# A change to a kernel

A Trainium2 kernel in raw Bass. Each change is traced through the code before it is run; then its result is given, and at the end why.

## The inputs

From the reference program:

~~~python
D_MODEL = 1024
BATCH = 1
SEQ = 1024
DEPTH = 1
DEC_BATCH = 8
DEC_SEQ = 8
PAST_LEN = 2048
PAGE_SIZE = 128
D_SSM = D_MODEL // 2
SSM_GROUP = 16
N_SSM_GROUPS = D_SSM // SSM_GROUP
SSM_STATE = 64
D_ATT = D_MODEL - D_SSM
HEAD_DIM = 64
N_HEADS = D_ATT // HEAD_DIM
N_KV_HEADS = 4
Q_PER_KV = N_HEADS // N_KV_HEADS
N_IDX_HEADS = 4
IDX_DIM = 64
TOPK_KEYS = 256
Q_BLOCK = 128
N_EXPERTS = 64
TOP_K_EXPERTS = 6
D_EXPERT = 256
ROUTED_SCALE = 2.5
MOE_BLOCK = 128
ALPHA = (2 * DEPTH) ** 0.25
BETA = (8 * DEPTH) ** -0.25
LN_EPS = 1e-5
DT_MIN = 1e-3
DT_MAX = 1e-1
IN_SIZES = (D_SSM, N_HEADS * HEAD_DIM, N_KV_HEADS * HEAD_DIM, N_KV_HEADS * HEAD_DIM,
            N_IDX_HEADS * IDX_DIM, IDX_DIM, N_IDX_HEADS)
kernel_name = 'hymba_s5_dsa_moe_decode_step'
~~~

The reference program's inputs, by name, type and shape:

~~~text
x_prompt: float32 [1, 1024, 1024]
x_sample: float32 [8, 8, 1024]
c_prompt: float32 [1, 1024]
c_sample: float32 [8, 1024]
cache_k: float32 [1, 160, 128, 4, 64]
cache_v: float32 [1, 160, 128, 4, 64]
cache_kidx: float32 [1, 160, 128, 64]
state_ssm_re: float32 [1, 8, 32, 64]
state_ssm_im: float32 [1, 8, 32, 64]
page_table: int32 [8, 16]
w_ada: float32 [1, 1024, 6144]
b_ada: float32 [1, 6144]
w_in: float32 [1, 1024, 1860]
ssm_a_re: float32 [1, 32, 64]
ssm_a_im: float32 [1, 32, 64]
ssm_log_dt: float32 [1, 32]
ssm_b_re: float32 [1, 32, 64, 16]
ssm_b_im: float32 [1, 32, 64, 16]
ssm_c_re: float32 [1, 32, 16, 64]
ssm_c_im: float32 [1, 32, 16, 64]
ssm_d: float32 [1, 512]
w_glu: float32 [1, 512, 512]
b_glu: float32 [1, 512]
g_ssm_out: float32 [1, 512]
g_att_out: float32 [1, 512]
w_out: float32 [1, 1024, 1024]
ln1_g: float32 [1, 1024]
ln1_b: float32 [1, 1024]
w_router: float32 [1, 1024, 64]
b_router: float32 [1, 64]
w_e1: float32 [1, 64, 1024, 256]
w_e3: float32 [1, 64, 1024, 256]
w_e2: float32 [1, 64, 256, 1024]
w_s1: float32 [1, 1024, 256]
w_s3: float32 [1, 1024, 256]
w_s2: float32 [1, 256, 1024]
ln2_g: float32 [1, 1024]
ln2_b: float32 [1, 1024]
~~~

## The kernel

This version passes the check below. Parts that the changes do not touch are left out, as marked.

~~~python
from contextlib import ExitStack
import numpy as np
import concourse.bass as bass
from concourse import mybir
from concourse.alu_op_type import AluOpType as ALU
ACT = mybir.ActivationFunctionType
F32 = mybir.dt.float32
BF16 = mybir.dt.bfloat16
I32 = mybir.dt.int32
U16 = mybir.dt.uint16
AX = mybir.AxisListType.X
P = 128
D = 1024
KD = D // P
SEQ = 1024
NB, NT = 8, 8
NS = NB * NT
TOK = SEQ + NS
TILES = SEQ // P
D_SSM = 512
GROUPS, GCH, STATES = 32, 16, 64
PAIRS = GROUPS // 2
# ... lines 23 to 25 left out
HEADS, KVH, HD = 8, 4, 64
IH, IDX = 4, 64
TOPK = 256
PAST, PAGE = 2048, 128
PAGES = PAST // PAGE
KEYS = PAST + NT
EXPERTS, TOPE, FE = 64, 6, 256
# ... lines 33 to 35 left out
C_U, C_Q, C_K, C_QI, C_V, C_KI, C_WI, C_END = 0, 512, 1024, 1280, 1536, 1792, 1856, 1860
FROM_V, FROM_QI = 1280, 1536
VK = C_END - C_V
SH1, SC1, G1, SH2, SC2, G2 = (i * D for i in range(6))
SUB = 64
LANES, QUEUES = P // SUB, 6
TRIOS = QUEUES // LANES
# ... lines 43 to 52 left out
def new_sem(nc, name):
    HELD.append(nc.alloc_semaphore(name))
    return HELD[-1]
# ... lines 56 to 59 left out
class Chain:
    def __init__(self, sem):
        self.sem, self.n = sem, 0
    def did(self, ins):
        self.n += 1
        ins.then_inc(self.sem, 1)
        return self.n
def make_constants(nc, cst):
    with ExitStack() as ctx:
        made = new_sem(nc, "constants_made")
        block = ctx.enter_context(nc.Block())
        @block.gpsimd
        def _(pool):
            nc.gpsimd.memset(cst["ident"][:], 0.0).then_inc(made, 1)
            nc.gpsimd.memset(cst["ones"][:], 1.0).then_inc(made, 1)
            nc.gpsimd.memset(cst["before"][:], 1.0).then_inc(made, 1)
            pool.wait_ge(made, 3)
            nc.gpsimd.affine_select(out=cst["ident"][:], in_=cst["ident"][:], pattern=[[-1, P]],
                                    compare_op=ALU.not_equal, fill=1.0, base=0,
                                    channel_multiplier=1).then_inc(made, 1)
            nc.gpsimd.affine_select(out=cst["before"][:], in_=cst["before"][:], pattern=[[1, P]],
# ... lines 81 to 89 stand in the diff
            return ctx.enter_context(nc.sbuf_tensor(name, shape, dt))
        def sem(name):
# ... lines 92 to 114 stand in the diff
                    sp.dma_start(xt[:, t % XR], a["x_prompt"][0].rearrange("(c s) d -> s c d", s=LC)[t]
                                 ).then_inc(x_land[t % XR], 16)
                else:
                    sp.dma_start(xt[0:NS, t % XR], a["x_sample"].rearrange("b t d -> (b t) d")
                                 ).then_inc(x_land[t % XR], 16)
            sp.dma_start(c_rows[0:1], a["c_prompt"]).then_inc(c_in, 16)
            sp.dma_start(c_rows[1:NR], a["c_sample"]).then_inc(c_in, 16)
            sp.dma_start(z["ar"][:], a["ssm_a_re"][0].rearrange("(m g) p -> m (g p)", g=2)).then_inc(z["landed"], 16)
            sp.dma_start(z["ai"][:], a["ssm_a_im"][0].rearrange("(m g) p -> m (g p)", g=2)).then_inc(z["landed"], 16)
            sp.dma_start(z["ldt"][:], a["ssm_log_dt"][0].rearrange("(m g) -> m g", g=2)).then_inc(z["landed"], 16)
# ... lines 125 to 138 stand in the diff
            sp.wait_ge(x_ps, 2 * (TILES - XR) + 2)
# ... lines 140 to 151 stand in the diff
            def read_x(g):
                t, c = divmod(g, 2)
                act.wait_ge(x_ps, g + 1)
                if t < TILES:
                    nc.scalar.copy(hT[:, 4 * c:4 * c + 4, t:SEQ:LC],
                                   psum[:, 4 + g % XB, :].rearrange("p (j q) -> p j q", j=4)).then_inc(x_read, 1)
# ... lines 158 to 162 left out
            for g in range(4):
                read_x(g)
            act.wait_ge(z["sin_in"], 1)
            nc.scalar.activation(z["w3"][:], z["w1"][:], ACT.Sin)
# ... lines 167 to 175 stand in the diff
            nc.vector.memset(cT[:], 0.0).then_inc(cT_sb, 1)
            dve.wait_ge(silu_done, 1)
            nc.vector.tensor_tensor(c_sig[:], c_sig[:], c_rows[:], ALU.mult).then_inc(silu_done, 1)
            dve.wait_ge(cT_ps, 1)
            dve.wait_ge(cT_sb, 1)
# ... lines 181 to 192 stand in the diff
                src = psum[rows, bank, 0:KD * NR].rearrange("p (k r) -> p k r", k=KD)
                if l < 2:
                    nc.vector.tensor_copy(modT[rows, 0], src)
                else:
                    nc.vector.tensor_scalar(modT[rows, 1], src, 1.0, None, ALU.add)
        @block.tensor
        def _(pe):
# ... lines 200 to 210 stand in the diff
                for c in range(2 if t < TILES else 1):
                    g = 2 * t + c
                    if g >= XB:
                        pe.wait_ge(x_read, g - XB + 1)
                    bank = psum[:, 4 + g % XB]
# ... lines 216 to 218 left out
                    else:
                        for k in range(KD):
                            mm = pe.transpose(bank[:, k * NS:(k + 1) * NS], xt[0:NS, t % XR, k:D:KD],
                                              ident[0:NS, 0:NS])
                    mm.then_inc(x_ps, 1)
            pe.wait_ge(silu_done, 2)
            for k in range(KD):
# ... lines 226 to 261 stand in the diff
        groups = []
        for s in range(LC):
            groups += [("u", s, 0)]
        cuts = [(0, 384), (384, 736), (736, TOK)]
        for name, n in (("q", 4), ("k", 2), ("qi", 2)):
# ... lines 267 to 269 left out
        groups += [("us", 0, 0), ("vk", TILES, 0)]
        groups += [("vk", t, 0) for t in range(TILES)]
        groups += [("krow", t, 0) for t in range(TILES + 1)]
        groups += [("ki", t, 0) for t in range(0, TILES + 1, 4)]
# ... lines 274 to 279 stand in the diff
        M, H = PAIRS, CH // 2
# ... lines 281 to 292 stand in the diff
            done(nc.gpsimd.tensor_copy(rsq[:, 0, 1], cf[:, ROW_AT[6]]))
            n, cur = 1, 0
            while n < H:
                nar = [P, M, n]
                er, ei = (rsq[:, cur, i].unsqueeze(2).broadcast_to(nar) for i in range(2))
# ... lines 298 to 308 left out
                tt(new_d, c, d, ALU.mult)
                done(tt(rt[:, 1, :, 0], d, c, ALU.mult))
                tt(new_c, new_c, rt[:, 0, :, 0], ALU.subtract)
                done(tt(new_d, new_d, rt[:, 1, :, 0], ALU.add))
# ... lines 313 to 319 stand in the diff
                out = act_t["u"][:, :, i, :]
                return copy(out, bank.rearrange("p (g j) -> p g j", g=GROUPS)).then_inc(done, 1)
            if kind == "us":
                return copy(act_t["us"][NS:, :], bank[NS:, :]).then_inc(done, 1)
            if kind in ("q", "k", "qi"):
                dst = act_t[kind + "T"]
                out = dst[:, i, c[0]:c[1]]
                return copy(out, bank[:, 0:c[1] - c[0]]).then_inc(done, 1)
            if kind == "ki":
                n = min(4 * P, TOK - i * P)
                return copy(act_t["kiT"][:, 0, i * P:i * P + n], bank[:, 0:n]).then_inc(done, 1)
            n = tokens(i)[1]
            dst, width = {"vk": (vk, VK), "krow": (krow, KVH * HD)}[kind]
            return copy(dst[0:n, i, :], bank[0:n, 0:width]).then_inc(done, 1)
        @block.vector
        def _(dve):
# ... lines 336 to 341 left out
                                    ).then_inc(hs_mid, 1)
            dve.wait_ge(hs_mid, 1)
            nc.vector.tensor_tensor(hs, hs, modT[:, 0, :, 1:].unsqueeze(3).broadcast_to(shape), ALU.add
                                    ).then_inc(h_dve, 1)
# ... lines 346 to 360 stand in the diff
                nc.scalar.activation(hT[:, k, 0:SEQ], hT[:, k, 0:SEQ], ACT.Identity, bias=modT[:, 0, k, 0:1],
                                     scale=modT[:, 1, k, 0:1]).then_inc(h_act, 1)
            for g in range(1, len(groups), 2):
                act.wait_ge(ps_full, g + 1)
# ... lines 365 to 387 stand in the diff
                        vs = pe.matmul(rows[:, 0:VK], both[:, k], w[:, k, C_V:C_END], **flags)
                    us.then_inc(ps_full, 1)
                    vs.then_inc(ps_full, 1)
                    continue
                if (kind, i) == ("vk", TILES):
                    continue
                if kind == "krow":
                    first, n = tokens(i)
                    if i == 0:
                        wait_read(pe, max(j for j, x in enumerate(groups) if x[0] == "k"))
# ... lines 398 to 402 left out
                if kind == "ki":
                    if i == 0:
                        wait_read(pe, max(j for j, x in enumerate(groups) if x[0] == "vk"))
# ... lines 406 to 413 left out
                for k in range(KD):
                    flags = dict(start=(k == 0), stop=(k == KD - 1))
                    if g == 0:
                        pe.wait_ge(h_dve if k < H_DVE else h_act, k + 1 if k < H_DVE else k + 1 - H_DVE)
                    if kind == "u":
                        mm = pe.matmul(bank, hT[:, k, i:SEQ:LC], w[:, k, C_U:C_Q], **flags)
                    elif kind == "vk":
# ... lines 421 to 439 stand in the diff
    M = PAIRS
    PR, PI, FR, FI, R8, C8, S8 = ROW_AT
    ar, ai, ldt, dt, mag, ang, rows, ei, w1, w2, w3, w4, e1, e2, e3 = (z[n] for n in (
        "ar", "ai", "ldt", "dt", "mag", "ang", "rows", "ei", "w1", "w2", "w3", "w4", "e1", "e2", "e3"))
    def seq(ins):
        dve.wait_ge(chain.sem, chain.did(ins))
    def tt(out, x, y, op):
        seq(nc.vector.tensor_tensor(out, x, y, op))
    def ts(out, x, s1, s2, op0, op1=ALU.bypass):
        if s2 is None:
            seq(nc.vector.tensor_scalar(out, x, s1, None, op0))
        else:
            seq(nc.vector.tensor_scalar(out, x, s1, s2, op0, op1))
# ... lines 453 to 466 left out
    def cmul(orr, oi, xr, xi, yr, yi, t1):
        tt(orr, xr, yr, ALU.mult)
        tt(t1, xi, yi, ALU.mult)
        tt(orr, orr, t1, ALU.subtract)
        tt(oi, xr, yi, ALU.mult)
        tt(t1, xi, yr, ALU.mult)
        tt(oi, oi, t1, ALU.add)
# ... lines 474 to 491 left out
    nc.vector.tensor_scalar(w2[:], w2[:], float(np.pi / 2), None, ALU.add).then_inc(z["sin_in"], 1)
# ... lines 493 to 496 left out
    nc.vector.tensor_copy(rows[:, C8], w4[:])
    seq(nc.vector.tensor_copy(rows[:, S8], w3[:]))
    for _ in range(3):
# ... lines 500 to 505 stand in the diff
    tt(rows[:, PI + 1], ang[:], w3[:], ALU.mult)
    for n in range(2, LC + 1):
        h = n // 2
        cmul(rows[:, PR + n], rows[:, PI + n], rows[:, PR + h], rows[:, PI + h],
             rows[:, PR + n - h], rows[:, PI + n - h], e1[:])
    tt(e1[:], ar[:], ar[:], ALU.mult)
# ... lines 512 to 518 stand in the diff
    tt(e1[:], e1[:], e2[:], ALU.add)
    tt(rows[:, FR], e1[:], e3[:], ALU.mult)
    tt(e1[:], ni, ar[:], ALU.mult)
    tt(e2[:], w1[:], ai[:], ALU.mult)
    tt(e1[:], e1[:], e2[:], ALU.subtract)
    nc.vector.tensor_tensor(rows[:, FI], e1[:], e3[:], ALU.mult).then_inc(z["made"], 1)
def ssm_tables_phase(nc, cst, psum, a, o, t, s):
    M = PAIRS
    with ExitStack() as ctx:
        def sb(name, shape, dt=F32):
            return ctx.enter_context(nc.sbuf_tensor(name, shape, dt))
        def sem(name):
            return new_sem(nc, name)
        cf = s["cf"]
# ... lines 533 to 539 left out
        cT = sb("c_T", [P, 2, M, GCH])
# ... lines 541 to 558 left out
        chain = Chain(sem("ssm_chain"))
        block = ctx.enter_context(nc.Block())
# ... lines 561 to 586 left out
        def _(pool):
            nc.gpsimd.memset(shift[:], 0.0).then_inc(shift_made, 1)
            pool.wait_ge(shift_made, 1)
            nc.gpsimd.affine_select(out=shift[:], in_=shift[:], pattern=[[-1, shift.shape[1]]],
                                    compare_op=ALU.not_equal, fill=1.0, base=0,
                                    channel_multiplier=1).then_inc(shift_made, 1)
            pool.wait_ge(d_land, 16)
            nc.gpsimd.affine_select(out=dmat[:], in_=dmat[:], pattern=[[0, GROUPS], [-1, GCH]],
                                    compare_op=ALU.is_equal, fill=0.0, base=-(LC - 1) * GCH,
                                    channel_multiplier=1).then_inc(dmat_made, 1)
# ... lines 597 to 623 left out
        def _(dve):
            def seq(ins):
                dve.wait_ge(chain.sem, chain.did(ins))
            def tt(out, x, y, op):
                seq(nc.vector.tensor_tensor(out, x, y, op))
            def cmul(*products):
                for orr, oi, xr, xi, yr, yi, t1, t2 in products:
                    nc.vector.tensor_tensor(orr, xr, yr, ALU.mult)
                    nc.vector.tensor_tensor(t1, xi, yi, ALU.mult)
                    nc.vector.tensor_tensor(oi, xr, yi, ALU.mult)
                    last = nc.vector.tensor_tensor(t2, xi, yr, ALU.mult)
                seq(last)
                for orr, oi, _, _, _, _, t1, t2 in products:
                    nc.vector.tensor_tensor(orr, orr, t1, ALU.subtract)
                    last = nc.vector.tensor_tensor(oi, oi, t2, ALU.add)
                seq(last)
            PR, PI, FR, FI, R8, C8, S8 = ROW_AT
            rot, low, half = s["rot"], t["rot_low"], CH // 2
            levels = half.bit_length() - 1
            er, ei = (rsq[:, levels % 2, i].unsqueeze(2).broadcast_to([P, M, half]) for i in range(2))
# ... lines 644 to 730 left out
def ssm_scan_phase(nc, cst, psum, a, o, scr, t, s):
    M, QM = PAIRS, 4
    with ExitStack() as ctx:
        def sb(name, shape, dt=F32):
            return ctx.enter_context(nc.sbuf_tensor(name, shape, dt))
        def sem(name):
            return new_sem(nc, name)
# ... lines 738 to 746 left out
        ROUNDS, COLS = PAIRS // 4, 32
# ... lines 748 to 752 left out
        chain = Chain(sem("scan_chain"))
        block = ctx.enter_context(nc.Block())
# ... lines 755 to 762 left out
        def _(sp):
            for i, n in enumerate(("state_ssm_re", "state_ssm_im")):
                sp.dma_start(h0[:, i], a[n][0].rearrange("b (m g) p -> (b m) (g p)", g=2)).then_inc(h0_land, 16)
            for j in range(4):
                sp.wait_ge(ys_read, 2 * j + 2)
                sp.dma_start(scr["ys"].rearrange("(b t) (q j r) -> j b t q r", t=NT, j=4, r=2 * GCH)[j],
                             ys[COLS * j:COLS * j + NB].rearrange("p (t q r) -> p t q r", t=NT, r=2 * GCH)
                             ).then_inc(fin_out, 16)
            sp.wait_ge(fin_read, 1)
            states_out(sp, 0)
            sp.wait_ge(fin_out, 16 * 8)
        @block.vector
        def _(dve):
            def seq(ins):
                dve.wait_ge(chain.sem, chain.did(ins))
            def tt(out, x, z, op):
                seq(nc.vector.tensor_tensor(out, x, z, op))
# ... lines 780 to 832 left out
        def _(act):
# ... lines 834 to 838 left out
            for j in range(4):
                own = slice(COLS * j, COLS * j + NB)
# ... lines 841 to 915 left out
def index_phase(nc, cst, psum, a, t, x):
    TURN, SETS = 4, NB // 4
    with ExitStack() as ctx:
        def sb(name, shape, dt=F32):
            return ctx.enter_context(nc.sbuf_tensor(name, shape, dt))
        def sem(name):
            return new_sem(nc, name)
# ... lines 923 to 934 left out
        qi = sb("qi", [P, NB, IH, NT])
# ... lines 936 to 952 left out
        chain = Chain(sem("index_chain"))
# ... lines 954 to 957 left out
        first = sum(1 for ch in chunks if ch[0] in EARLY)
        sign_order = [(i, b) for half in range(2) for b in range(16 * half, 16 * half + 16) for i in SIGNED]
        per_batch = len(sign_order) // NB
        block = ctx.enter_context(nc.Block())
        @block.sync
        def _(sp):
            for r in range(8):
                sp.dma_start(pt[r:P:8], a["page_table"].rearrange("b j -> j b"),
                             allow_slow_non_contiguous=True).then_inc(pt_land, 16)
            for h in range(IH):
                for half in range(2):
                    sp.dma_start(qib[64 * half:64 * half + 64, h],
                                 t["qiT"][64 * (h % 2):64 * (h % 2) + 64, h // 2, SEQ:TOK]).then_inc(qib_land, 16)
# ... lines 971 to 976 left out
                    nc.gpsimd.tensor_scalar(dw[:, i % 2, h], cst["ident"][:], wis[:, i, h:h + 1], None, ALU.mult
                                            ).then_inc(dw_made, 1)
# ... lines 979 to 1072 left out
        def _(dve):
            def seq(ins):
                dve.wait_ge(chain.sem, chain.did(ins))
            def weigh(n):
                i, c0, c1 = chunks[n]
                acc = psc[:, score_off(i) + c0:score_off(i) + c1]
                for h in range(IH):
                    dve.wait_ge(r_made, 2 * n + h // 2 + 1)
                    if h == 0:
                        ins = nc.vector.tensor_scalar(acc, relu[:, 0, 0:c1 - c0], wis[:, i, 0:1], None, ALU.mult)
                    else:
                        dve.wait_ge(r_used, IH * n + h)
                        ins = nc.vector.scalar_tensor_tensor(acc, relu[:, h, 0:c1 - c0], wis[:, i, h:h + 1], acc,
# ... lines 1086 to 1232 left out
        self.nc, self.dve, self.chain, self.k, self.regions = nc, dve, chain, k, regions
        self.g = len(regions)
    def seq(self, ins):
        self.dve.wait_ge(self.chain.sem, self.chain.did(ins))
    def prepare(self, r):
        nc, k = self.nc, self.k
        rows, src, first, n, _ = self.regions[r]
# ... lines 1240 to 1256 left out
        for r, (rows, _, first, n, _) in enumerate(self.regions):
# ... lines 1258 to 1269 left out
        for r, (rows, _, first, n, _) in enumerate(self.regions):
# ... lines 1271 to 1276 left out
        nc, k, seq = self.nc, self.k, self.seq
        rows, _, first, n, out = self.regions[r]
# ... lines 1279 to 1285 left out
        seq(nc.vector.scalar_tensor_tensor(s_, l, tl, s_, ALU.is_gt, ALU.add, accum_out=cnt))
# ... lines 1287 to 1297 left out
        rows, _, _, n, _ = self.regions[0]
# ... lines 1299 to 1302 left out
        nc, k, seq = self.nc, self.k, self.seq
        rows, _, first, n, _ = self.regions[0]
# ... lines 1305 to 1314 left out
        rows = self.regions[0][0]
# ... lines 1316 to 1321 left out
    return g | {n: new_sem(nc, name + "_" + n) for n in ("keys_ready", "counted", "compared", "stepped")}
# ... lines 1323 to 1327 left out
    nc.scalar.activation(junk, src, ACT.Sign, bias=g["nb"][:, b % 2:b % 2 + 1], accum_out=g["sum"][:]
                         ).then_inc(g["counted"], 1)
# ... lines 1330 to 1338 left out
    n, at = (i + 1) * P, sum((j + 1) * P for j in EARLY + SIGNED if j < i)
# ... lines 1340 to 1342 left out
    regions, at = [], 0
# ... lines 1344 to 1350 left out
    def sb(name, shape, dt=F32):
        return ctx.enter_context(nc.sbuf_tensor(name, shape, dt))
# ... lines 1353 to 1364 left out
    RING = 4
# ... lines 1366 to 1368 left out
        def sb(name, shape, dt=F32):
            return ctx.enter_context(nc.sbuf_tensor(name, shape, dt))
        def sem(name):
            return new_sem(nc, name)
# ... lines 1373 to 1381 left out
        chain = Chain(sem("search_chain"))
        block = ctx.enter_context(nc.Block())
        @block.gpsimd
        def _(pool):
            for b in range(32):
                sign_step(nc, pool, keys, b)
# ... lines 1388 to 1541 left out
        def sb(name, shape, dt=F32):
            return ctx.enter_context(nc.sbuf_tensor(name, shape, dt))
        def sem(name):
            return new_sem(nc, name)
# ... lines 1546 to 1555 left out
        both, own = sb("both", [P, LN, KVH]), sb("own", [P, KVH])
# ... lines 1557 to 1566 left out
        chain = Chain(sem("sample_chain"))
        block = ctx.enter_context(nc.Block())
# ... lines 1569 to 1602 left out
        def _(sp):
            for b in range(NB):
                sp.dma_start(vn[:, b], t["v"][b * NT:(b + 1) * NT, TILES]).then_inc(vn_land, 16)
            for s in range(TWOS):
                sp.wait_ge(o_made, s + 1)
                for l in range(LN):
                    b = LN * s + l
                    sp.dma_start(scr["os"][b * NT:(b + 1) * NT].rearrange("t (h d) -> h t d", h=HEADS),
                                 os_[l * HT:(l + 1) * HT, s % 2]).then_inc(o_out[s % 2], 16)
            for i in range(2):
                sp.wait_ge(o_out[i], 16 * NB // 2)
# ... lines 1614 to 1634 left out
            def seq(ins):
                dve.wait_ge(chain.sem, chain.did(ins))
# ... lines 1637 to 1645 left out
            nc.vector.tensor_copy(rep[:], cst["ident"][0:NS, 0:NS].rearrange("r (b t) -> r b t", b=NB)
                                  .unsqueeze(2).broadcast_to([NS, NB, HEADS, NT])).then_inc(setup, 1)
# ... lines 1648 to 1801 left out
        def sb(name, shape, dt=F32):
            return ctx.enter_context(nc.sbuf_tensor(name, shape, dt))
        def sem(name):
            return new_sem(nc, name)
# ... lines 1806 to 1819 left out
        block = ctx.enter_context(nc.Block())
# ... lines 1821 to 1850 left out
        def _(sp):
            sp.dma_start(yss[:], scr["ys"]).then_inc(ys_land, 16)
            sp.dma_start(att[0:NS, TILES], scr["os"]).then_inc(os_land, 16)
            sp.dma_start(wg[:], a["w_glu"][0].rearrange("(p k) n -> p k n", k=KH)).then_inc(wg_land, 16)
            sp.dma_start(bg[:], a["b_glu"][0].partition_broadcast(P)).then_inc(wg_land, 16)
            sp.dma_start(gcol[:, 0], a["g_ssm_out"][0].rearrange("(p k) -> p k", k=KH)).then_inc(wg_land, 16)
            sp.dma_start(gcol[:, 1], a["g_att_out"][0].rearrange("(p k) -> p k", k=KH)).then_inc(wg_land, 16)
            load_out(sp, a, scr, w_next)
# ... lines 1859 to 1951 left out
def out_phase(nc, cst, psum, a, scr, mixT, aff, w, w_next):
    NTL = TILES + 1
    with ExitStack() as ctx:
        def sb(name, shape, dt=F32):
            return ctx.enter_context(nc.sbuf_tensor(name, shape, dt))
        def sem(name):
            return new_sem(nc, name)
# ... lines 1959 to 1961 left out
        xr = sb("xr", [P, 2, D])
# ... lines 1963 to 1980 left out
        chain = Chain(sem("out_chain"))
        block = ctx.enter_context(nc.Block())
        CHUNKS = ((0, 4), (4, 8), (8, 9))
# ... lines 1984 to 2033 left out
        def _(pool):
            nc.gpsimd.memset(zero[:], 0.0).then_inc(zero_made, 1)
            pool.wait_ge(mod_land, 16 * OUT_LOADS)
            for i in range(NTL):
                s = i // TILES
                pool.wait_ge(xhat, i + 1)
                if i >= 2:
                    pool.wait_ge(x1_out[i % 2], 16 * (i // 2))
                nc.gpsimd.tensor_tensor(part(i, x1), part(i, xr), lg[s], ALU.mult).then_inc(x1_made, 1)
                pool.wait_ge(x1_made, 2 * i + 1)
                nc.gpsimd.tensor_tensor(part(i, x1), part(i, x1), lb[s], ALU.add).then_inc(x1_made, 1)
# ... lines 2045 to 2093 left out
            def seq(ins):
                dve.wait_ge(chain.sem, chain.did(ins))
            dve.wait_ge(mod_land, 16 * OUT_LOADS)
            nc.vector.tensor_tensor(pair[:, 0], cst["ident"][:, 0:NS], cst["ident"][:, NS:], ALU.add)
            nc.vector.tensor_tensor(pair[:, 1], cst["ident"][:, 0:NS], cst["ident"][:, NS:], ALU.add
                                    ).then_inc(pair_made, 1)
# ... lines 2100 to 2140 left out
        def _(pe):
# ... lines 2142 to 2207 left out
            both = pair[:].rearrange("p a b -> p (a b)")
# ... lines 2209 to 2239 left out
        self.at, self.end = start, end
# ... lines 2241 to 2256 left out
def route_phase(nc, cst, psum, a, scr, mixT, aff, r, w_shared):
    NTL = TILES + 1
    NE = NTL * EXPERTS
    with ExitStack() as ctx:
        def sb(name, shape, dt=F32):
            return ctx.enter_context(nc.sbuf_tensor(name, shape, dt))
        def sem(name):
            return new_sem(nc, name)
        w13, w2, br = w_shared["w13"], w_shared["w2"], w_shared["br"]
# ... lines 2266 to 2281 left out
        rows, row_at, step_at = sb("r_rows", [P, P]), sb("row_at", [P, TOPE, NTL]), sb("step_at", [P, TOPE, NTL])
# ... lines 2283 to 2312 left out
        chain = Chain(sem("route_chain"))
        block = ctx.enter_context(nc.Block())
        @block.sync
        def _(sp):
            def fetch(rank):
                e = sp.value_load(tab[0:1, T_EXP + rank:T_EXP + rank + 1], min_val=0, max_val=EXPERTS - 1)
                fetch_up(sp, a, r["wx"], e, rank, wx_land[rank % 2])
                fetch_down(sp, a, r["wx"], e, rank, w2_land[rank % 2])
            sp.wait_ge(tab_made, 1)
            for rank in range(PRE):
                if rank >= 1:
                    sp.wait_ge(wx_land[(rank - 1) % 2], 32 * ((rank + 1) // 2))
                    sp.wait_ge(w2_land[(rank - 1) % 2], 16 * ((rank + 1) // 2))
                fetch(rank)
# ... lines 2327 to 2381 left out
            def seq(ins):
                dve.wait_ge(chain.sem, chain.did(ins))
# ... lines 2384 to 2593 left out
        def _(pe):
            def up(i):
# ... lines 2596 to 2598 left out
                for k in range(KD):
# ... lines 2600 to 2603 left out
                    for l in range(2):
                        own = w13[:, k].rearrange("p (j f l) -> p l j f", j=2, l=2)[:, l]
# ... lines 2606 to 2667 left out
def expert_phase(nc, cst, psum, a, scr, r, w_next):
    UNROLL, RING = 2 * TRIOS, 3
    with ExitStack() as ctx:
        def sb(name, shape, dt=F32):
            return ctx.enter_context(nc.sbuf_tensor(name, shape, dt))
        def sem(name):
            return new_sem(nc, name)
        wx, w_land, w2_land, tab = r["wx"], r["wx_land"], r["w2_land"], r["tab"]
        hg_rest = sb("hg", [P, RING - 1, D])
        hg = [r["rows0"][:]] + [hg_rest[:, j] for j in range(RING - 1)]
        hT = sb("hT_x", [P, 2, KD, P])
# ... lines 2679 to 2681 left out
        spare, seed = sb("spare_x", [P, 2]), sb("seed_x", [P, 4])
# ... lines 2683 to 2688 left out
        block = ctx.enter_context(nc.Block())
# ... lines 2690 to 2819 left out
        def _(pe):
# ... lines 2821 to 2852 left out
            def body(b, j, turn, n):
# ... lines 2854 to 2869 left out
                for c in range(2):
                    for k in range(2):
                        for l, at in enumerate(lanes):
                            w2 = wx[:, LANES * (j % TRIOS) + l, 2 * KD * FE:].rearrange("p (k n) -> p k n", k=2)
# ... lines 2874 to 2880 left out
def final_buffers(nc, ctx):
    def sb(name, width):
        return ctx.enter_context(nc.sbuf_tensor(name, [P, width], F32))
# ... lines 2884 to 2886 left out
def load_final(sp, a, scr, w):
    sp.dma_start(w["x1_first"][:], scr["x1"][0:P]).then_inc(w["land"], 16)
    for name, whole in (("g2", scr["mod"][0, G2:G2 + D]), ("lg", a["ln2_g"][0]), ("lb", a["ln2_b"][0])):
        sp.dma_start(w[name][0][:], whole.partition_broadcast(P)).then_inc(w["land"], 16)
        for c in range(2):
            own = w[name][1][c * NS:(c + 1) * NS]
# ... lines 2893 to 2897 left out
def final_phase(nc, cst, psum, a, o, scr, w):
    NTL, WARM = TILES + 1, 13
    with ExitStack() as ctx:
        def sb(name, shape, dt=F32):
            return ctx.enter_context(nc.sbuf_tensor(name, shape, dt))
        def sem(name):
            return new_sem(nc, name)
# ... lines 2905 to 2914 left out
        block = ctx.enter_context(nc.Block())
# ... lines 2916 to 2939 left out
        def _(pe):
# ... lines 2941 to 2953 left out
            both = pair[:].rearrange("p a b -> p (a b)")
# ... lines 2955 to 2981 left out
        def _(dve):
            def front(i):
                s = i // TILES
                at = f[0][:, i, 0:wide(i)]
                if i == 0:
# ... lines 2987 to 2989 left out
                    both = f[1][:, 0]
                else:
                    dve.wait_ge(summed, i)
                    bank = 2 * ((i - 1) % 4)
                    both = psum[:, bank:bank + 2, :].rearrange("p a b -> p (a b)") if i < TILES else psum[:, bank, :]
# ... lines 2995 to 3005 left out
            nc.vector.tensor_tensor(pair[:, 0], cst["ident"][:, 0:NS], cst["ident"][:, NS:], ALU.add)
            nc.vector.tensor_tensor(pair[:, 1], cst["ident"][:, 0:NS], cst["ident"][:, NS:], ALU.add
                                    ).then_inc(pair_made, 1)
# ... lines 3009 to 3018 left out
def hymba_step(nc, a, o):
    scr = {}
    HELD.clear()
    def dram(name, shape, dt=F32):
        scr[name] = nc.dram_tensor("scr_" + name, shape, dt).ap()
# ... lines 3024 to 3030 left out
    with ExitStack() as ctx:
        def sb(name, shape, dt=F32):
            return ctx.enter_context(nc.sbuf_tensor(name, shape, dt))
        psum = ctx.enter_context(nc.psum_tensor("psum", [P, 8, 512], F32))
        steady = sb("constants", [P, 3 * P])
        cst = {n: steady[:, i * P:(i + 1) * P] for i, n in enumerate(("ident", "ones", "before"))} | {"warm": steady}
        modT = sb("modT", [P, 2, KD, 1 + NB])
# ... lines 3038 to 3040 left out
        cf = early.enter_context(nc.sbuf_tensor("cf", [P, NQ, PAIRS], F32, side="right"))
        w_ctx = ctx.enter_context(ExitStack())
        w_in = w_ctx.enter_context(nc.sbuf_tensor("w", [P, KD, C_END], F32, side="right"))
# ... lines 3044 to 3050 stand in the diff
            att = sbm("att", [P, TILES + 1, D_SSM])
# ... lines 3052 to 3057 stand in the diff
                t |= {"qT": sbp("qT", [P, 4, TOK]), "kT": sbp("kT", [P, 2, TOK]), "qiT": sbp("qiT", [P, 2, TOK]),
                      "kiT": sbp("kiT", [P, 1, TOK]), "vk": sbp("vk", [P, TILES + 1, VK])}
                t |= {"v": t["vk"][:, :, 0:KVH * HD], "kiwi": t["vk"][:, :, KVH * HD:],
# ... lines 3061 to 3067 stand in the diff
                        return ssm.enter_context(nc.sbuf_tensor(name, shape, dt))
                    s = {"toep": sbs("toep", [P, GROUPS, LC, GCH]), "wT": sbs("ssm_wT", [P, 2, PAIRS, P]),
                         "ca": sbs("ssm_ca", [P, 2, PAIRS, LC, GCH]), "rot": sbs("rot", [P, 2, PAIRS, CH]),
                         "r8": sbs("r8", [P, PAIRS]), "a8": sbs("a8", [P, 2, PAIRS]), "spare": t["spare"], "cf": cf,
# ... lines 3072 to 3087 left out
            wx = mix_ctx.enter_context(nc.sbuf_tensor("wx", [P, QUEUES, WLEN], F32, side="right"))
            w_out = out_buffers(nc, Room(wx, 0, PRE * WLEN))
            room = Room(wx, PRE * WLEN, QUEUES * WLEN)
# ... lines 3091 to 3125 left out
    for name, shape in _OUTS:
# ... lines 3127 to 3130 left out
~~~

## The check

Each version is built for the chip and then run in the instruction-level simulator with its race detector on. The run must end, and the outputs must be finite and agree with the reference within bounds. A version can fail by a data race, a semaphore race, a deadlock, NaN or inf, wrong values, a read of memory that it has not written, or a refusal by the build. The simulator fills memory that was never written with NaN and refuses most reads of bytes that still belong to an earlier tile.

## Change 1, to the kernel above

~~~diff
--- before.py
+++ after.py
@@ -81,9 +81,11 @@
                                     compare_op=ALU.is_gt, fill=0.0, base=0,
                                     channel_multiplier=-1).then_inc(made, 1)
             pool.wait_ge(made, 5)
-def ada_phase(nc, cst, psum, a, scr, modT, cf, hT, w_next, w_land, mod_out):
+MOD_LANES, MOD_COLS = 4, 2048
+def ada_phase(nc, cst, psum, a, scr, modT, hT, w_next, w_land, mod_out, late, z, chain):
     NR = 1 + NB
-    LANES, LBANKS, RING, XR, XB = 4, 3, 2, 2, 3
+    LANES, RING, XR, XB = MOD_LANES, 6, 2, 3
+    cT, bada_late = late["cT"], late["bada"]
     XG = 2 * TILES + 1
     with ExitStack() as ctx:
         def sb(name, shape, dt=F32):
@@ -92,23 +94,20 @@
             return new_sem(nc, name)
         c_rows = sb("c_rows", [NR, D])
         c_sig = sb("c_sig", [NR, D])
-        cT = sb("cT", [P, KD, 32])
-        wa = sb("wa", [P, RING, 6 * D])
+        wa = sb("wa", [P, RING, MOD_COLS])
         xt = sb("xt", [P, XR, D])
-        bada = sb("bada", [P, LBANKS, 512])
-        mod = sb("mod", [P, LBANKS, 512])
+        bada = sb("bada", [P, 512])
+        mod = sb("mod", [P, 512])
         c_in, silu_done, cT_ps, cT_sb = sem("c_in"), sem("silu_done"), sem("cT_ps"), sem("cT_sb")
         w_in = [sem(f"wa_in{i}") for i in range(RING)]
         x_land = [sem(f"x_land{i}") for i in range(XR)]
         b_clear, b_in, mod_ps, mod_sb = sem("b_clear"), sem("b_in"), sem("mod_ps"), sem("mod_sb")
         mT_ps, x_ps, x_read = sem("mT_ps"), sem("x_ps"), sem("x_read")
-        z = ssm_row_buffers(nc, ctx)
-        chain = Chain(sem("rows_chain"))
         block = ctx.enter_context(nc.Block())
         @block.sync
         def _(sp):
             def load_wa(k):
-                sp.dma_start(wa[:, k % RING], a["w_ada"][0].rearrange("(p k) n -> p k n", k=KD)[:, k]
+                sp.dma_start(wa[:, k % RING], a["w_ada"][0].rearrange("(p k) n -> p k n", k=KD)[:, k, 0:MOD_COLS]
                              ).then_inc(w_in[k % RING], 16)
             def load_x(t):
                 if t < TILES:
@@ -125,14 +124,14 @@
             load_wa(0)
             sp.wait_ge(b_clear, 1)
             for l in range(LANES):
-                sp.dma_start(bada[32 * l:32 * l + NR],
-                             a["b_ada"][0].rearrange("(b l c) -> l b c", l=LANES, c=512)[l].partition_broadcast(NR)
-                             ).then_inc(b_in, 16)
+                bias = a["b_ada"][0].rearrange("(b l c) -> l b c", l=LANES, c=512)[l]
+                sp.dma_start(bada[32 * l:32 * l + NR], bias[0].partition_broadcast(NR)).then_inc(b_in, 16)
             load_wa(1)
             for t in range(XR):
                 load_x(t)
-            for k in range(RING, KD):
-                sp.wait_ge(mod_ps, k - RING + 1)
+            for k in range(2, KD):
+                if k >= RING:
+                    sp.wait_ge(mod_ps, k - RING + 1)
                 load_wa(k)
                 sp.wait_ge(x_ps, 2 * (k - XR) + 2)
                 load_x(k)
@@ -140,12 +139,24 @@
             load_x(TILES)
             w_all = a["w_in"][0].rearrange("(p k) n -> p k n", k=KD)
             sp.dma_start(w_next[:, :, C_U:C_Q], w_all[:, :, C_U:C_Q]).then_inc(w_land[0], 16)
-            sp.dma_start(w_next[:, :, C_Q:C_QI], w_all[:, :, C_Q:FROM_V]).then_inc(w_land[1], 16)
+            for m in range(2):
+                for n in range(2):
+                    own = slice(C_Q + 256 * m, C_Q + 256 * (m + 1))
+                    sp.dma_start(w_next[:, :, own].rearrange("p k (a n d) -> n p k a d", a=2, n=2)[n],
+                                 w_all[:, :, own].rearrange("p k (n a d) -> n p k a d", n=2, a=2)[n]
+                                 ).then_inc(w_land[1], 16)
+            sp.dma_start(w_next[:, :, C_K:C_QI], w_all[:, :, C_K:FROM_V]).then_inc(w_land[1], 16)
             sp.dma_start(w_next[:, :, C_QI:C_V], w_all[:, :, FROM_QI:C_KI]).then_inc(w_land[1], 16)
             sp.dma_start(w_next[:, :, C_V:C_KI], w_all[:, :, FROM_V:FROM_QI]).then_inc(w_land[1], 16)
             sp.dma_start(w_next[:, :, C_KI:], w_all[:, :, C_KI:]).then_inc(w_land[1], 16)
+            for l in range(LANES):
+                bias = a["b_ada"][0].rearrange("(b l c) -> l b c", l=LANES, c=512)[l]
+                sp.dma_start(bada_late[32 * l:32 * l + NR], bias[1:].partition_broadcast(NR)
+                             ).then_inc(late["b_in"], 16)
+            sp.wait_ge(mod_out, 16 * LANES)
         @block.gpsimd
         def _(pool):
+            nc.gpsimd.memset(bada_late[:], 0.0)
             nc.gpsimd.memset(bada[:], 0.0).then_inc(b_clear, 1)
         @block.scalar
         def _(act):
@@ -167,9 +178,9 @@
             nc.scalar.activation(z["w4"][:], z["w2"][:], ACT.Sin).then_inc(z["sin_out"], 1)
             for g in range(4, XG):
                 read_x(g)
-            act.wait_ge(mod_sb, LBANKS)
+            act.wait_ge(mod_sb, 1)
             for l in range(LANES):
-                act.dma_start(scr["mod"].rearrange("r (b l c) -> l r b c", l=LANES, c=512)[l],
+                act.dma_start(scr["mod"].rearrange("r (b l c) -> l b r c", l=LANES, c=512)[l, 0],
                               mod[32 * l:32 * l + NR]).then_inc(mod_out, 16)
         @block.vector
         def _(dve):
@@ -181,12 +192,9 @@
             nc.vector.tensor_copy(cT[:, :, 0:NR], psum[:, 0, 0:KD * NR].rearrange("p (k r) -> p k r", k=KD)
                                   ).then_inc(cT_sb, 1)
             ssm_rows(nc, dve, chain, z)
-            dve.wait_ge(z["ps"], 1)
-            nc.vector.tensor_copy(cf[:].rearrange("p q m -> p (q m)"), psum[:, 7, 0:NQ * PAIRS]).then_inc(z["read"], 1)
             dve.wait_ge(mod_ps, KD)
             dve.wait_ge(b_in, 16 * LANES)
-            for b in range(LBANKS):
-                nc.vector.tensor_tensor(mod[:, b], psum[:, 1 + b, :], bada[:, b], ALU.add).then_inc(mod_sb, 1)
+            nc.vector.tensor_tensor(mod[:], psum[:, 1, :], bada[:], ALU.add).then_inc(mod_sb, 1)
             dve.wait_ge(mT_ps, 1)
             for l, bank in enumerate((4, 5, 6, 0)):
                 rows = slice(64 * (l % 2), 64 * (l % 2) + 64)
@@ -200,11 +208,9 @@
             ident = cst["ident"]
             def mod_rows(k):
                 pe.wait_ge(w_in[k % RING], 16 * (k // RING + 1))
-                for b in range(LBANKS):
-                    for l in range(LANES):
-                        n = LANES * b + l
-                        mm = pe.matmul(psum[32 * l:32 * l + 32, 1 + b, :], cT[:, k],
-                                       wa[:, k % RING, n * 512:(n + 1) * 512], start=(k == 0), stop=(k == KD - 1))
+                for l in range(LANES):
+                    mm = pe.matmul(psum[32 * l:32 * l + 32, 1, :], cT[:, k],
+                                   wa[:, k % RING, l * 512:(l + 1) * 512], start=(k == 0), stop=(k == KD - 1))
                 mm.then_inc(mod_ps, 1)
             def turn_x(t):
                 pe.wait_ge(x_land[t % XR], 16 * (t // XR + 1))
@@ -226,36 +232,34 @@
                 mm = pe.transpose(psum[:, 0, k * NR:(k + 1) * NR], c_sig[:, k:D:KD], ident[0:NR, 0:NR])
             mm.then_inc(cT_ps, 1)
             pe.wait_ge(cT_sb, 2)
-            for k in range(RING):
+            for k in range(2):
                 mod_rows(k)
             for t in range(XR):
                 turn_x(t)
-            for k in range(RING, KD):
+            for k in range(2, KD):
                 mod_rows(k)
                 turn_x(k)
             turn_x(TILES)
-            pe.wait_ge(z["made"], 1)
-            for q in range(NQ):
-                mm = pe.transpose(psum[:, 7, q * PAIRS:(q + 1) * PAIRS], z["rows"][:, q], ident[0:PAIRS, 0:PAIRS])
-            mm.then_inc(z["ps"], 1)
             pe.wait_ge(mod_sb, 1)
             pe.wait_ge(x_read, XG)
             for l, bank in enumerate((4, 5, 6, 0)):
                 rows = slice(32 * l, 32 * l + NR)
                 for k in range(KD):
                     mm = pe.matmul(psum[64 * (l % 2):64 * (l % 2) + 64, bank, k * NR:(k + 1) * NR],
-                                   mod[rows, 0, k:512:KD], ident[rows, 32 * l:32 * l + NR], start=True, stop=True)
+                                   mod[rows, k:512:KD], ident[rows, 32 * l:32 * l + NR], start=True, stop=True)
             mm.then_inc(mT_ps, 1)
-def project_phase(nc, cst, psum, a, o, modT, act_t, hT, w, w_land, mod_out, cf):
-    H_DVE = 5
+def project_phase(nc, cst, psum, a, o, scr, modT, act_t, hT, w, w_land, mod_out, cf, late, z, chain):
+    H_DVE, RINGS, CHUNKS = 5, 7, 2 * KD
+    FIRST_CHUNK, CF_AT = 8, 5
     with ExitStack() as ctx:
         def sb(name, shape, dt=F32):
             return ctx.enter_context(nc.sbuf_tensor(name, shape, dt))
         def sem(name):
             return new_sem(nc, name)
-        wq = sb("wq", [P, KD, 4, P])
+        wl = sb("w_late", [P, 2, MOD_COLS])
         vk, krow = act_t["vk"], act_t["krow"]
-        wq_made = sem("wq_made")
+        wl_land = [sem(f"w_late_land{i}") for i in range(2)]
+        late_ps, late_sb = sem("late_ps"), sem("late_sb")
         ps_full = sem("ps_full")
         dve_read, act_read = sem("dve_read"), sem("act_read")
         hs_mid, h_dve, h_act = sem("hs_mid"), sem("h_dve"), sem("h_act")
@@ -274,6 +278,9 @@
         def wait_read(eng, g):
             eng.wait_ge(dve_read, g // 2 + 1)
             eng.wait_ge(act_read, (g + 1) // 2)
+        def chunk_behind(g):
+            n = g - FIRST_CHUNK
+            return n if 0 <= n < KD else n - 1 if KD < n <= CHUNKS else None
         def tokens(t):
             return (t * P, P) if t < TILES else (SEQ, NS)
         block = ctx.enter_context(nc.Block())
@@ -281,12 +288,28 @@
         rot, rsq = act_t["rot_low"], act_t["rsq"]
         rt = sb("rt", [P, 2, M, H // 2])
         turns = Chain(sem("turn_chain"))
+        @block.sync
+        def _(sp):
+            for n in range(CHUNKS):
+                b, k = divmod(n, KD)
+                if n >= 2:
+                    sp.wait_ge(late_ps, n - 1)
+                at = MOD_COLS * (1 + b)
+                sp.dma_start(wl[:, n % 2], a["w_ada"][0].rearrange("(p k) n -> p k n", k=KD)[:, k, at:at + MOD_COLS]
+                             ).then_inc(wl_land[n % 2], 16)
+            for b in range(2):
+                sp.wait_ge(late_sb, b + 1)
+                for l in range(MOD_LANES):
+                    sp.dma_start(scr["mod"].rearrange("r (b l c) -> l b r c", l=MOD_LANES, c=512)[l, 1 + b],
+                                 late["bada"][32 * l:32 * l + 1 + NB, b]).then_inc(mod_out, 16)
+            sp.wait_ge(mod_out, 16 * 3 * MOD_LANES)
         @block.gpsimd
         def _(pool):
             def done(ins):
                 pool.wait_ge(turns.sem, turns.did(ins))
             def tt(out, x, y, op):
                 return nc.gpsimd.tensor_tensor(out, x, y, op)
+            pool.wait_ge(z["read"], 1)
             nc.gpsimd.memset(rot[:, 0, :, 0], 1.0)
             nc.gpsimd.memset(rot[:, 1, :, 0], 0.0)
             nc.gpsimd.tensor_copy(rsq[:, 0, 0], cf[:, ROW_AT[5]])
@@ -313,7 +336,7 @@
                 n, cur = 2 * n, 1 - cur
         def evacuate(eng, g):
             kind, i, c = groups[g]
-            bank = psum[:, g % 8]
+            bank = psum[:, g % RINGS]
             done = dve_read if g % 2 == 0 else act_read
             copy = nc.vector.tensor_copy if g % 2 == 0 else nc.scalar.copy
             if kind == "u":
@@ -346,15 +369,18 @@
             for g in range(0, len(groups), 2):
                 dve.wait_ge(ps_full, g + 1)
                 evacuate(dve, g)
-                if g == 2:
-                    dve.wait_ge(w_land[1], 64)
-                    nc.vector.tensor_copy(
-                        wq[:].rearrange("p k (m a) (n d) -> p k m a n d", m=2, n=2)[:, :, 0],
-                        w[:, :, C_Q:C_Q + 256].rearrange("p k (n a d) -> p k a n d", n=2, a=2))
-                    nc.vector.tensor_copy(
-                        wq[:].rearrange("p k (m a) (n d) -> p k m a n d", m=2, n=2)[:, :, 1],
-                        w[:, :, C_Q + 256:C_K].rearrange("p k (n a d) -> p k a n d", n=2, a=2)
-                    ).then_inc(wq_made, 1)
+                if g == 0:
+                    ssm_rows_rest(nc, dve, chain, z)
+                if g == CF_AT + 1:
+                    dve.wait_ge(z["ps"], 1)
+                    nc.vector.tensor_copy(cf[:].rearrange("p q m -> p (q m)"), psum[:, RINGS, 0:NQ * PAIRS]
+                                          ).then_inc(z["read"], 1)
+                for b in range(2):
+                    if g == FIRST_CHUNK + (KD + 1) * b + KD:
+                        dve.wait_ge(late["b_in"], 16 * MOD_LANES)
+                        dve.wait_ge(late_ps, KD * (b + 1))
+                        nc.vector.tensor_tensor(late["bada"][:, b], psum[:, RINGS, :], late["bada"][:, b], ALU.add
+                                                ).then_inc(late_sb, 1)
         @block.scalar
         def _(act):
             for k in range(H_DVE, KD):
@@ -365,23 +391,37 @@
                 evacuate(act, g)
         @block.tensor
         def _(pe):
+            def late_rows(n):
+                b, k = divmod(n, KD)
+                pe.wait_ge(wl_land[n % 2], 16 * (n // 2 + 1))
+                if b == 0 and k == 0:
+                    pe.wait_ge(z["read"], 1)
+                if b == 1 and k == 0:
+                    pe.wait_ge(late_sb, 1)
+                for l in range(MOD_LANES):
+                    mm = pe.matmul(psum[32 * l:32 * l + 32, RINGS, :], late["cT"][:, k],
+                                   wl[:, n % 2, l * 512:(l + 1) * 512], start=(k == 0), stop=(k == KD - 1))
+                mm.then_inc(late_ps, 1)
             for g, (kind, i, c) in enumerate(groups):
-                bank = psum[:, g % 8]
-                if g >= 8:
-                    if g % 2 == 0:
-                        pe.wait_ge(dve_read, (g - 8) // 2 + 1)
-                    else:
-                        pe.wait_ge(act_read, (g - 8) // 2 + 1)
+                bank = psum[:, g % RINGS]
+                if g - 1 == CF_AT:
+                    pe.wait_ge(z["made"], 1)
+                    for q in range(NQ):
+                        mm = pe.transpose(psum[:, RINGS, q * PAIRS:(q + 1) * PAIRS], z["rows"][:, q],
+                                          cst["ident"][0:PAIRS, 0:PAIRS])
+                    mm.then_inc(z["ps"], 1)
+                if chunk_behind(g - 1) is not None:
+                    late_rows(chunk_behind(g - 1))
+                if g >= RINGS:
+                    wait_read(pe, g - RINGS)
                 if g == 0:
                     pe.wait_ge(w_land[0], 16)
                 if kind == "q" and i == 0 and c[0] == 0:
-                    pe.wait_ge(w_land[1], 64)
-                    pe.wait_ge(wq_made, 1)
+                    pe.wait_ge(w_land[1], 16 * 8)
                 if kind == "us":
                     pe.wait_ge(h_dve, H_DVE + 1)
-                    pe.wait_ge(mod_out, 64)
-                    wait_read(pe, g + 1 - 8)
-                    rows, both = psum[0:NS, (g + 1) % 8], hT[:, :, SEQ:TOK]
+                    wait_read(pe, g + 1 - RINGS)
+                    rows, both = psum[0:NS, (g + 1) % RINGS], hT[:, :, SEQ:TOK]
                     for k in range(KD):
                         flags = dict(start=(k == 0), stop=(k == KD - 1))
                         us = pe.matmul(bank[NS:], both[:, k], w[:, k, C_U:C_Q], **flags)
@@ -421,19 +461,20 @@
                         first, n = tokens(i)
                         mm = pe.matmul(bank[:, 0:VK], hT[:, k, first:first + n], w[:, k, C_V:C_END], **flags)
                     else:
-                        lhs = wq[:, k, i, :] if kind == "q" else \
-                            w[:, k, {"k": C_K, "qi": C_QI}[kind] + i * P:{"k": C_K, "qi": C_QI}[kind] + (i + 1) * P]
+                        first = {"q": C_Q, "k": C_K, "qi": C_QI}[kind] + i * P
+                        lhs = w[:, k, first:first + P]
                         mm = pe.matmul(bank[:, 0:c[1] - c[0]], lhs, hT[:, k, c[0]:c[1]], **flags)
                 mm.then_inc(ps_full, 1)
 NQ = 2 * (LC + 1) + 5
 ROW_AT = 0, LC + 1, 2 * LC + 2, 2 * LC + 3, 2 * LC + 4, 2 * LC + 5, 2 * LC + 6
-def ssm_row_buffers(nc, ctx):
-    def sb(name, shape, dt=F32):
-        return ctx.enter_context(nc.sbuf_tensor(name, shape, dt))
+def ssm_row_buffers(nc, room):
     M = PAIRS
-    z = {"ldt": sb("ldt", [M, 2]), "dt": sb("dt", [M, 2]), "rows": sb("rows", [M, NQ, P]),
-         "ei": sb("ei", [M, P], I32)}
-    z |= {n: sb(n, [M, P]) for n in ("ar", "ai", "mag", "ang", "w1", "w2", "w3", "w4", "e1", "e2", "e3")}
+    names = ("ar", "ai", "mag", "ang", "w1", "w2", "w3", "w4", "e1", "e2", "e3", "ei")
+    z = {n: room[0:M, i * P:(i + 1) * P] for i, n in enumerate(names)}
+    at = len(names) * P
+    z |= {"rows": room[0:M, at:at + NQ * P].rearrange("m (q x) -> m q x", q=NQ), "ei": z["ei"].bitcast(I32)}
+    at += NQ * P
+    z |= {"ldt": room[0:M, at:at + 2], "dt": room[0:M, at + 2:at + 4]}
     z |= {n: new_sem(nc, "rows_" + n) for n in ("landed", "sin_in", "sin_out", "made", "ps", "read")}
     return z
 def ssm_rows(nc, dve, chain, z):
@@ -500,6 +541,21 @@
         cmul(e1[:], e2[:], rows[:, C8], rows[:, S8], rows[:, C8], rows[:, S8], e3[:])
         nc.vector.tensor_copy(rows[:, C8], e1[:])
         seq(nc.vector.tensor_copy(rows[:, S8], e2[:]))
+def ssm_rows_rest(nc, dve, chain, z):
+    PR, PI, FR, FI, R8, C8, S8 = ROW_AT
+    ar, ai, ang, rows, w1, w3, w4, e1, e2, e3 = (z[n] for n in (
+        "ar", "ai", "ang", "rows", "w1", "w3", "w4", "e1", "e2", "e3"))
+    def seq(ins):
+        dve.wait_ge(chain.sem, chain.did(ins))
+    def tt(out, x, y, op):
+        seq(nc.vector.tensor_tensor(out, x, y, op))
+    def cmul(orr, oi, xr, xi, yr, yi, t1):
+        tt(orr, xr, yr, ALU.mult)
+        tt(t1, xi, yi, ALU.mult)
+        tt(orr, orr, t1, ALU.subtract)
+        tt(oi, xr, yi, ALU.mult)
+        tt(t1, xi, yr, ALU.mult)
+        tt(oi, oi, t1, ALU.add)
     nc.vector.memset(rows[:, PR], 1.0)
     nc.vector.memset(rows[:, PI], 0.0)
     tt(rows[:, PR + 1], ang[:], w4[:], ALU.mult)
@@ -512,7 +568,7 @@
     tt(e2[:], ai[:], ai[:], ALU.mult)
     tt(e1[:], e1[:], e2[:], ALU.add)
     seq(nc.vector.reciprocal(e3[:], e1[:]))
-    ts(w1[:], rows[:, PR + 1], -1.0, None, ALU.add)
+    seq(nc.vector.tensor_scalar(w1[:], rows[:, PR + 1], -1.0, None, ALU.add))
     ni = rows[:, PI + 1]
     tt(e1[:], w1[:], ar[:], ALU.mult)
     tt(e2[:], ni, ai[:], ALU.mult)
@@ -3044,7 +3100,9 @@
         hT = w_ctx.enter_context(nc.sbuf_tensor("hT", [P, KD, TOK], F32, side="right"))
         w_land = [new_sem(nc, n) for n in ("w_u_land", "w_land")]
         mod_out = new_sem(nc, "mod_out")
-        ada_phase(nc, cst, psum, a, scr, modT, cf, hT, w_in, w_land, mod_out)
+        late = {"cT": w_ctx.enter_context(nc.sbuf_tensor("cT", [P, KD, 32], F32, side="right")),
+                "bada": w_ctx.enter_context(nc.sbuf_tensor("bada_late", [P, 2, 512], F32, side="right")),
+                "b_in": new_sem(nc, "b_late_in")}
         with ExitStack() as mixers:
             def sbm(name, shape, dt=F32):
                 return mixers.enter_context(nc.sbuf_tensor(name, shape, dt))
@@ -3052,6 +3110,8 @@
             t = {"u": sbm("u", [P, GROUPS, LC, GCH]), "us": sbm("us", [P, D_SSM]),
                  "spare": att[:].rearrange("p t c -> p (t c)"), "rows_out": new_sem(nc, "rows_out"),
                  "k_out": new_sem(nc, "k_out"), "rsq": sbm("rsq", [P, 2, 2, PAIRS])}
+            z, rows_chain = ssm_row_buffers(nc, t["spare"]), Chain(new_sem(nc, "rows_chain"))
+            ada_phase(nc, cst, psum, a, scr, modT, hT, w_in, w_land, mod_out, late, z, rows_chain)
             with ExitStack() as projected:
                 def sbp(name, shape, dt=F32):
                     return projected.enter_context(nc.sbuf_tensor(name, shape, dt))
@@ -3061,7 +3121,7 @@
                       "krow": t["spare"][:, 0:(TILES + 1) * KVH * HD].rearrange("p (t c) -> p t c", t=TILES + 1),
                       "rot_low": t["spare"][:, (TILES + 1) * KVH * HD:(TILES + 1) * KVH * HD + PAIRS * CH].rearrange(
                           "p (i m c) -> p i m c", i=2, m=PAIRS)}
-                project_phase(nc, cst, psum, a, o, modT, t, hT, w_in, w_land, mod_out, cf)
+                project_phase(nc, cst, psum, a, o, scr, modT, t, hT, w_in, w_land, mod_out, cf, late, z, rows_chain)
                 w_ctx.close()
                 with ExitStack() as ssm:
                     def sbs(name, shape, dt=F32):
~~~

### Trace

1. Hunks in order.
- `ada_phase`: RING 6 with 2048-column `wa` slots; `bada` and `mod` shrink to one 512 block; `cT` and `bada_late` come from outside; `z` and `chain` become arguments.
- SP in ada: weight load per third; q columns permuted by four DMAs into `w_land[1]`; late bias DMAs into `late["b_in"]`; a wait `mod_out` 64.
- Pool: memset of `bada_late`. ACT: stores block 0 of `mod`. DVE: `cf` copy removed, one add. PE: one mod bank (1), bank 7 transposes removed.
- `project_phase`: 7-bank ring, bank 7 for `cf` and late rows; new SP block with `wl`, `wl_land`, `late_ps`, `late_sb`; pool waits `z["read"]`; DVE runs `ssm_rows_rest`, the `cf` copy and the late adds; PE runs transposes and `late_rows`.
- `ssm_row_buffers` carved from `spare`; `ssm_rows` split in two.
- `hymba_step`: new right-side buffers; ada moved inside `mixers`.

2. Ada weights. KD = 8. SP loads k=0,1, then k=2..5 without a `mod_ps` wait into slots 2..5, and k=6 after `mod_ps` 1, which follows PE's read of slot 0. PE waits `16 * (k // RING + 1)`: 16 for k=0..5, 32 for 6 and 7. SP's `x_ps` wait at k=2 is 2, given by turn_x(0), which needs only slots 0 and 1. No cycle here.

3. Bias. Does the late DMA overlap the pool memset? The DMA follows `b_clear` ≥ 1, attached to the second memset. The Trainium skill says each Q7 core starts instruction N+1 only after its own share of N, and completion needs all eight cores, so the first memset has landed too. Shapes: `bias[1:]` is [2,512], broadcast over NR=9 rows, into `[9,2,512]`. They agree.

4. `mod_out`. Four DMAs in ada bring 64, waited there by SP. Project adds eight: 64 + 128 = 192 = `16 * 3 * MOD_LANES`. The removed PE wait of 64 is replaced by these two.

5. q permutation. Destination column order is (a n d) and source (n a d), as in the old `wq` copy; 4 + 4 DMAs make 128 = `16 * 8`. The removed `wq_made` wait had only that copy to protect.

6. `z` in `spare`. `att` gives 9 × 512 = 4608 columns. Twelve names take 0..1536, `rows` with NQ=23 takes 1536..4480, `ldt` and `dt` end at 4484. `krow` covers 0..2304 and `rot_low` starts at 2304, so both overlap. Pool's `pool.wait_ge(z["read"], 1)` comes after `z["ps"]`, which comes after PE read every row. The krow evacuations wait on `ps_full` of groups far beyond 6, after the same transposes on PE. Both overlaps are ordered.

7. `ssm_rows_rest` names: each of ar, ai, ang, rows, w1, w3, w4, e1, e2, e3 is unpacked; `ts` was replaced by a direct `tensor_scalar`. R8, C8 and S8 remain in the first part. The ada block ends before the second part starts.

8. Space in project, bytes per partition. Right: w 59520, hT 34816, cT 1024, bada_late 4096, cf 1472 = 100928. Left: constants 1536, modT 576, att 18432, u 16384, us 2048, rsq 256 = 39232. Project: qT 17408, kT 8704, qiT 8704, kiT 4352, vk 11664, wl 16384, rt 4096 = 71312. Total 211472 against about 212,800 usable. Ada: 39232 + 100928 + 69632 = 209792. Both fit by printed lines; lines 3038 to 3040 are left out.

9. Seven-bank ring. `wait_read(pe, g - RINGS)` at g=7 asks dve_read 1, act_read 0: group 0 read. At g=8: dve_read 1, act_read 1: groups 0 and 1 read. At "us", `wait_read(pe, g + 1 - RINGS)` covers the second bank. The parity change is handled because both counters are waited.

10. Bank 7, first user. At g=6 (`g - 1 == CF_AT`) PE waits `z["made"]`; DVE supplies it after evacuating group 0, needing nothing further from PE. DVE at g=6 = `CF_AT + 1`, an even number it does visit, waits `z["ps"]` and copies `cf`. PE's `late_rows(0)` at g=9 waits `z["read"]`, reachable since group 6 is issued.

11. Late chunks. `chunk_behind(g)` for g=8..15 gives 0..7; for 16 gives n=8, None; for 17..24 gives 8..15. So PE issues chunk 7 at its g=16, chunk 8 at its g=18 and chunk 15 at its g=25. Ring `wl`: chunk n ≥ 2 waits `late_ps` n−1, after PE has read slot n % 2. Sound.

12. Does DVE drain both halves? The test is `if g == FIRST_CHUNK + (KD + 1) * b + KD`. For b=0: 8 + 0 + 8 = 16. DVE's loop is `for g in range(0, len(groups), 2)`, so 16 is visited, `late_ps` 8 is met, `late_sb` becomes 1, and PE's chunk 8 passes `pe.wait_ge(late_sb, 1)`.

13. For b=1: 8 + 9 + 8 = 25. The loop visits 0, 2, …, 24, 26, …; 25 is odd and belongs to ACT's `range(1, len(groups), 2)`, which has no late add. The body for b=1 is therefore never emitted. Is there another increment? `late_sb` is made inside `project_phase`, and its only printed `.then_inc(late_sb, 1)` is that one.

14. Consequence. SP runs `for b in range(2): sp.wait_ge(late_sb, b + 1)`. For b=0 it passes and sends four DMAs. For b=1 it waits for 2, while the count stays at 1. SP never reaches the last four DMAs nor `mod_out` 192, so the project block never ends. PE, DVE and ACT do finish their own parts: after chunk 15 PE needs nothing from `late_sb` 2.

15. Other places. The late add in place on `late["bada"][:, b]` waits `b_in` 64 and reads bank 7 after `late_ps` 8; PE writes bank 7 again only after `late_sb` 1. No bank conflict there, and no earlier race was found in steps 2 to 11.

16. Ranking. The missing second late add is fixed by arithmetic and happens on every schedule. The tight space of step 8 is only a residual build risk, as the printed sum fits. The expected result is a hang: SP waits for ever on `late_sb` ≥ 2 in the project phase.

Verdict before the run: it deadlocks (chance of passing: 3 in 100).

### Result

The version was refused by the build.

~~~text
AssertionError: Cannot rearrange SBTensorHandle or PSumTensorHandle across different partitions
  line 3188, in kernel: hymba_step(nc, a, o)
  line 3114, in hymba_step: ada_phase(nc, cst, psum, a, scr, modT, hT, w_in, w_land, mod_out, late, z, rows_chain)
  line 107, in ada_phase: @block.sync
  line 145, in _: sp.dma_start(w_next[:, :, own].rearrange("p k (a n d) -> n p k a d", a=2, n=2)[n],
~~~

## Trying a fix

The build refuses line 145 in the SP function of `ada_phase`: `w_next[:, :, own].rearrange("p k (a n d) -> n p k a d", a=2, n=2)[n]` moves `n` in front of `p`. `w_next` is an SBUF tensor, so its partitions must stay in dim 0; the DRAM view beside it is not so bound. The change added this line to replace `wq`. A repair must send source block 128n + 64j of each 256 columns to 128j + 64n, with `p` first. Plain 64-column slices do that with three dims a side. They make 8 q loads plus 4 others, so PE must wait for 16 * 12. The fault of steps 12 to 14 also stands: the late add for b=1 tests for odd g=25. A factor of KD + 2 gives 16 and 26, both even.

~~~diff
--- before.py
+++ after.py
@@ -142,8 +142,8 @@
             for m in range(2):
                 for n in range(2):
-                    own = slice(C_Q + 256 * m, C_Q + 256 * (m + 1))
-                    sp.dma_start(w_next[:, :, own].rearrange("p k (a n d) -> n p k a d", a=2, n=2)[n],
-                                 w_all[:, :, own].rearrange("p k (n a d) -> n p k a d", n=2, a=2)[n]
-                                 ).then_inc(w_land[1], 16)
+                    for j in range(2):
+                        dst = C_Q + 256 * m + 128 * j + 64 * n
+                        src = C_Q + 256 * m + 128 * n + 64 * j
+                        sp.dma_start(w_next[:, :, dst:dst + HD], w_all[:, :, src:src + HD]).then_inc(w_land[1], 16)
             sp.dma_start(w_next[:, :, C_K:C_QI], w_all[:, :, C_K:FROM_V]).then_inc(w_land[1], 16)
             sp.dma_start(w_next[:, :, C_QI:C_V], w_all[:, :, FROM_QI:C_KI]).then_inc(w_land[1], 16)
@@ -377,5 +377,5 @@
                                           ).then_inc(z["read"], 1)
                 for b in range(2):
-                    if g == FIRST_CHUNK + (KD + 1) * b + KD:
+                    if g == FIRST_CHUNK + (KD + 2) * b + KD:
                         dve.wait_ge(late["b_in"], 16 * MOD_LANES)
                         dve.wait_ge(late_ps, KD * (b + 1))
@@ -418,5 +418,5 @@
                     pe.wait_ge(w_land[0], 16)
                 if kind == "q" and i == 0 and c[0] == 0:
-                    pe.wait_ge(w_land[1], 16 * 8)
+                    pe.wait_ge(w_land[1], 16 * 12)
                 if kind == "us":
                     pe.wait_ge(h_dve, H_DVE + 1)
~~~

The destination slices keep `p` in dim 0, and the 12 loads bring exactly the 192 that PE waits for. PE issues chunk 15 at its g=25, before group 26, so DVE's wait for `late_ps` 16 after group 26 is met; `late_sb` reaches 2 and SP sends the last four stores. The remaining risks are a later build refusal, such as the `bitcast` of the carved `ei`, the tight SBUF total, and left-out lines that may rely on the eight-bank ring. Chance of passing: 77 in 100.

The patched version passed the check.

The run confirms that the rearrange was the fault of the build and that the version with all three hunks passes; it was not run on a chip. The patch cures the fault and adds no ordering edge beyond the waits of the late add for b=1, which is now emitted: the wait for 16 * 12 only matches the twelve loads. The late add of the second half now falls at g=26, a value that DVE's loop visits. No run tested that hunk alone, so the hang at b=1 rests on the code.

## Why change 1 failed

The rule comes from the message: a rearrange of an `SBTensorHandle` or `PSumTensorHandle` may not move the partition axis, even where an index straight afterwards would remove the axis put in front. The Trainium skill's SBUF page agrees that an operand's partitions come from dim 0 alone. Before the change, `wq` was filled through views that kept `p` first. The second fault was not run; its rule is that a test inside a stepped loop must name a value that the loop visits.

On a chip. The build refuses this version, so no program exists and nothing reaches a chip.

The trace in hindsight. Step 5 went wrong. It compared only the orders, "Destination column order is (a n d) and source (n a d)", counted 4 + 4 transfers, and closed without asking whether the destination view is legal. The removed `wq` copy had kept `p` first, `"p k (m a) (n d) -> p k m a n d"`, as do other printed SBUF views such as `"p (t q r) -> p t q r"`; patterns that lead with another axis, such as `"(b l c) -> l b c"`, are on DRAM.

Steps 12 to 14 name a second fault, and their arithmetic holds. The hang that they predict was never seen, since the build stopped first. The patched version moves the second late add to g = 26, after PE issues chunk 15 at its g = 25.

Step 16 carries the miss of step 5 forward: it names no build risk but the space of step 8 and expects a hang, while the build refused the version at the line that step 5 had passed.

To carry over. When a change to a kernel in raw Bass adds a `rearrange` to an SBUF or PSUM tensor, check that the partition axis stays first in the output pattern, even if an index straight afterwards would remove the axis put in front. Settle this before tracing semaphores, because the build meets it first.
